# A change to a kernel

A Trainium2 kernel in Tile. Each change is traced through the code before it is run; then its result is given, and at the end why.

## The inputs

From the reference program:

~~~python
D_MODEL = 1024
BATCH = 1
SEQ = 1024
DEPTH = 1
GDN_HEADS = 4
GDN_HEAD_DIM = 128
GDN_WIDTH = GDN_HEADS * GDN_HEAD_DIM
GDN_CONV = 4
GDN_CHUNK = 64
DIL_HEADS = 8
DIL_HEAD_DIM = 64
DIL_WIDTH = DIL_HEADS * DIL_HEAD_DIM
DIL_PATTERNS = ((128, 1), (512, 4), (2048, 16))
BAND_BLOCK = 128
MIX_WIDTH = GDN_WIDTH + DIL_WIDTH
IN_COLS = 3 * GDN_WIDTH + GDN_WIDTH + 2 * GDN_HEADS + 3 * DIL_WIDTH
D_FF = 2816
FFN_CONV = 3
EPS = 1e-6
kernel_name = "hymba_gdn_dilated_convffn"
_drawn_inputs = setup_inputs
def setup_inputs(seed: int = 0) -> dict:
    key = jax.random.key(seed)
    ks = jax.random.split(key, 14)
    f32 = jnp.float32
    x = jax.random.normal(ks[0], (BATCH, SEQ, D_MODEL), f32)
    norm1_w = 1.0 + 0.02 * jax.random.normal(ks[1], (DEPTH, D_MODEL), f32)
    w_in = jax.random.normal(ks[2], (DEPTH, D_MODEL, IN_COLS), f32) * D_MODEL ** -0.5
    conv_qkv_w = jax.random.normal(ks[3], (DEPTH, GDN_CONV, 3 * GDN_WIDTH), f32) * GDN_CONV ** -0.5
    a_log = jnp.log(jax.random.uniform(ks[4], (DEPTH, GDN_HEADS), f32, 1.0, 16.0))
    dt = jnp.exp(jax.random.uniform(ks[5], (DEPTH, GDN_HEADS), f32, math.log(1e-3), math.log(1e-1)))
    dt_bias = dt + jnp.log(-jnp.expm1(-dt))
    gdn_norm_w = 1.0 + 0.02 * jax.random.normal(ks[6], (DEPTH, GDN_HEAD_DIM), f32)
    w_out = jax.random.normal(ks[7], (DEPTH, MIX_WIDTH, D_MODEL), f32) * MIX_WIDTH ** -0.5
    norm2_w = 1.0 + 0.02 * jax.random.normal(ks[8], (DEPTH, D_MODEL), f32)
    w_up = jax.random.normal(ks[9], (DEPTH, D_MODEL, 2 * D_FF), f32) * D_MODEL ** -0.5
    ffn_conv_w = jax.random.normal(ks[10], (DEPTH, FFN_CONV, 2 * D_FF), f32) * FFN_CONV ** -0.5
    w_down = jax.random.normal(ks[11], (DEPTH, D_FF, D_MODEL), f32) * D_FF ** -0.5
    final_norm_w = 1.0 + 0.02 * jax.random.normal(ks[12], (D_MODEL,), f32)
    return {"x": x, "norm1_w": norm1_w, "w_in": w_in, "conv_qkv_w": conv_qkv_w,
            "a_log": a_log, "dt_bias": dt_bias, "gdn_norm_w": gdn_norm_w, "w_out": w_out,
            "norm2_w": norm2_w, "w_up": w_up, "ffn_conv_w": ffn_conv_w, "w_down": w_down,
            "final_norm_w": final_norm_w}
def setup_inputs(seed=0):
    import zlib
    import numpy as np
    out = dict(_drawn_inputs(seed))
    spreads = {}
    factors = {'norm1_w': 3.633, 'gdn_norm_w': 6.476, 'norm2_w': 12.03, 'final_norm_w': 8.342}
    for name, (base, spread) in spreads.items():
        noise = np.random.default_rng([zlib.crc32(name.encode()), seed]).standard_normal(out[name].shape)
        drawn = base * np.exp(spread * noise) if base else spread * noise
        out[name] = __import__('jax').numpy.asarray(drawn.astype(out[name].dtype))
    for name, factor in factors.items():
        out[name] = (out[name] * factor).astype(out[name].dtype)
    return out
~~~

## The kernel

This version passes the check below. Parts that the changes do not touch are left out, as marked.

~~~python
import numpy as np
from contextlib import ExitStack
import concourse.bass as bass
import concourse.tile as tile
from concourse import mybir
F32 = mybir.dt.float32
F32R = mybir.dt.float32r
AF = mybir.ActivationFunctionType
OP = mybir.AluOpType
AX = mybir.AxisListType
PSUM = bass.MemoryType.PSUM
DRAM = bass.MemoryType.DRAM
P = 128
S = 1024
KT = 8
H = 4
NCH = 8
FT = 22
NEG = -1.0e30
EPS = 1e-6
SLOTS = {"kT": 2, "kU": 2, "dv": 2, "dw": 2, "kt": 4, "uy": 5, "qa": 4, "ev": 2, "go": 2, "Xa": 7, "Xb": 9}
TURNS = {"kT*": ("kT", "kU"), "dv*": ("dv", "dw"), "X": ("Xa",) * 7 + ("Xb",) * 9}
HTAGS = ("kU", "kU", "dw", "dw", "kt", "kt", "kt", "kt", "uy", "uy", "uy", "uy", "uy", "qa", "qa", "qa", "qa",
         "ev", "ev", "go", "go") + ("Xa",) * 7
R1TAGS = ("kU", "kt", "qa", "uy", "kt", "qa", "uy", "ev", "kU", "dw", "uy")
R2TAGS = ("kt", "kt", "uy", "uy", "qa", "qa", "ev", "go", "go", "dw", "Xa")
PTAGS = ("Xb",) * 9 + ("Xa",) * 2
TOKEN = "pe"
SLACK = 3.0
HOP = 0.5
MSLACK = 1.0
DENSE = ([("k", 3), ("a", 0, 0), ("a", 0, 1)] + [(c, h) for h in range(4) for c in "qv"] + [("a", 0, 2)]
         + [("a", p, i) for p in (1, 2, 3) for i in range(3)] + [("z", h) for h in range(4)])
class Weave:
    def __init__(self):
        self.pe = 0.0
        self.free = {}
        self.ready = {}
        self.made = {}
        self.used = {}
        self.rings = {}
        self.streams = []
        self.done = set()
    def add(self, level, gen):
        self.streams.append([self.pe, level, len(self.streams), gen])
    def slot(self, tile, tag, bufs):
        ring = self.rings.setdefault(tag, [])
        name = tile.tensor.name
        self.ready[name] = self.used.get(ring[-bufs], 0.0) if len(ring) >= bufs else 0.0
        ring.append(name)
        return tile
    def slot_free(self, tag, bufs):
        ring = self.rings.get(tag, [])
        return self.used.get(ring[-bufs], 0.0) - self.pe if len(ring) >= bufs else 0.0
    def account(self, engine, us, outs, ins, lag):
        names = [a.tensor.name for a in outs + ins]
        free = max(self.free.get(engine, 0.0), self.pe)
        t = max([free] + [d.get(n, 0.0) for n in names for d in (self.ready, self.made)]) + us
        self.free[engine] = free + us
        for n in names:
            self.used[n] = max(self.used.get(n, 0.0), t + lag)
        for a in outs:
            self.ready[a.tensor.name] = t + lag
    def product(self, us, out, *ins):
        names = [a.tensor.name for a in ins] + [out.tensor.name]
        self.pe = max([self.pe] + [self.ready.get(n, 0.0) for n in names]) + us
        for n in names:
            self.used[n] = max(self.used.get(n, 0.0), self.pe + 0.25)
        self.made[out.tensor.name] = self.pe + 0.25
    def need(self, *tiles, slack=0.0):
        return max([0.0] + [self.ready.get(t.tensor.name, 0.0) for t in tiles]) - self.pe + slack
    def until(self, name):
        while name not in self.done:
            yield 0.3
    def run(self):
# ... lines 76 to 91 left out
class Engine:
    def __init__(self, wv, eng, name, fixed, per, lag=0.28):
        self.args = wv, eng, name, fixed, per, lag
    def __getattr__(self, op):
        wv, eng, name, fixed, per, lag = self.args
        def call(*a, **kw):
            aps = [x for x in a + tuple(kw.values()) if hasattr(x, "tensor")]
            acc = [kw["accum_out"]] if "accum_out" in kw else []
            n = float(np.prod(aps[0].shape[1:]))
            us = 0.3 + 0.165 * n if kw.get("op") == OP.pow else fixed + per * n
            wv.account(name, us, aps[:1] + acc, aps[1:], lag)
            return getattr(eng, op)(*a, **kw)
        return call
def hybrid_layer(tc, I, out):
    nc = tc.nc
    wv = Weave()
    ve = Engine(wv, nc.vector, "vector", 0.07, 0.00105)
    ac = Engine(wv, nc.scalar, "scalar", 0.12, 0.00085)
    po_ = Engine(wv, nc.gpsimd, "gpsimd", 0.15, 0.0021)
    sy = Engine(wv, nc.sync, "sync", 0.05, 0.00142, 2.2)
    es = ExitStack()
    cp = es.enter_context(tc.tile_pool(name="cp", bufs=1))
    wp = es.enter_context(tc.tile_pool(name="wp", bufs=1))
    lp = es.enter_context(tc.tile_pool(name="lp", bufs=1))
    sp = es.enter_context(tc.tile_pool(name="sp", bufs=1))
    pp_ = es.enter_context(tc.tile_pool(name="pp", bufs=2, space=PSUM))
    dp = es.enter_context(tc.tile_pool(name="dp", bufs=1, space=DRAM))
    def tile_(pool, shape, dt, name, tag, bufs):
        return wv.slot(pool.tile(list(shape), dt, name=name, tag=tag, bufs=bufs), tag, bufs)
    turns = {}
    def A(name, tag, dt=F32, shape=(P, 1024)):
        if tag in TURNS:
            i = turns[tag] = turns.get(tag, -1) + 1
            tag = TURNS[tag][i % len(TURNS[tag])]
        return tile_(lp, shape, dt, name, tag, SLOTS[tag])
    def X(name, dt=F32R):
        return A(name, "X", dt)
    def const(name, shape, src=None):
        t = cp.tile(list(shape), F32, name=name)
        if src is not None:
            sy.dma_start(t, src)
        return t
    order = mybir.DependencyInfo(mybir.DependencyClass.NoSync, mybir.DependencyReason.DATA)
    def after(inst, anchor):
        tc.add_manual_dep(inst.ins, anchor.ins.name, order, reason="keeps a slot free until it is needed")
    def mm(dst, lhs, rhs, us, start=True, stop=True, **kw):
        tc.stamp_issue_order_token(nc.tensor.matmul(dst, lhs, rhs, start=start, stop=stop, **kw).ins, TOKEN)
        wv.product(us, dst, lhs, rhs)
    def tp(dst, src):
        tc.stamp_issue_order_token(nc.tensor.transpose(dst, src, ident).ins, TOKEN)
        wv.product(0.11, dst, src)
    def mm3(dst, lhs, rhs, first, last, **kw):
        us = 0.2135 * rhs[0].shape[-1] / 512
        mm(dst, lhs[0], rhs[0], us, first, False, **kw)
        mm(dst, lhs[0], rhs[1], us, False, False, **kw)
        mm(dst, lhs[1], rhs[0], us, False, last, **kw)
    def split(src, hi, lo):
        ac.activation(hi, src, AF.Copy)
        ve.tensor_tensor(lo, src, hi.bitcast(F32), op=OP.subtract)
    def weight(src, n=1024):
        st = tile_(wp, [P, n], F32, "wst", "wst", 2)
        sy.dma_start(st, src)
        hi = tile_(wp, [P, n], F32R, "whi", "whi", 2)
        lo = tile_(wp, [P, n], F32R, "wlo", "wlo", 2)
        split(st, hi, lo)
        return hi, lo
    def wk(src):
        return [t.rearrange("p (k m) -> p k m", k=KT) for t in weight(src)]
    n1 = const("n1", [P, KT], I["n1"])
    ident = const("ident", [P, P], I["ident"])
    mhalf = const("mhalf", [P, NCH])
    ve.memset(mhalf, -0.5)
    phalf = const("phalf", [P, NCH])
    ve.memset(phalf, 0.5)
    def rsqrt(dst, src, n):
        po_.tensor_tensor(dst, src, mhalf[:, :n], op=OP.pow)
    mixer = dp.tile([8, P, S], F32, name="mixer")
    mdram = dp.tile([H, 32, 1024], F32, name="mdram")
    xdram = dp.tile([H, 32, 1024], F32, name="xdram")
    xtdram = dp.tile([H, 32, 1024], F32, name="xtdram")
    apark = dp.tile([4, 3, P, S], F32, name="apark")
    qpark = dp.tile([H, P, S], F32, name="qpark")
    atpark = dp.tile([H, P, S], F32, name="atpark")
    xpark = dp.tile([KT, P, S], F32, name="xpark")
    upark = dp.tile([FT, P, S], F32, name="upark")
    def bank(tag, name="ps"):
        return tile_(pp_, (P, 512), F32, name, tag, 2)
    def next_bank(tag, *tiles):
        while max(wv.need(*tiles), wv.slot_free(tag, 2)) > 0:
            yield max(wv.need(*tiles), wv.slot_free(tag, 2))
        return bank(tag)
    def half(i):
        return slice(i * 512, i * 512 + 512)
    def v8(t):
        return t.rearrange("p (c t) -> p c t", c=NCH)
    xs, xts = [], []
    acc = A("acc", "go")
    wk0 = []
    for k in range(KT):
        if k % 2 == 0:
            wst = tile_(wp, [P, 2, 384], F32, "wst", "wst", 2)
            sy.dma_start(wst, I["w0"][k // 2])
        xt = A("xt", ("kT*", "dv*")[k % 2])
        xts.append(xt)
        sy.dma_start(xt, I["xT"][k * P:(k + 1) * P, :])
        if k % 2 == 0:
            whi, wlo = [A(nm, "uy", F32R, (P, 2, 384)) if k < 4 else A(nm, "kt", F32R, (P, 2, 384))
                        for nm in ("whi", "wlo")]
            split(wst, whi, wlo)
            wk0.append((whi, wlo))
        hi = X("xhi")
        lo = X("xlo")
        ac.activation(hi, xt, AF.Copy, scale=n1[:, k:k + 1])
        ve.scalar_tensor_tensor(lo, xt, n1[:, k:k + 1], hi.bitcast(F32), op0=OP.mult, op1=OP.subtract)
        xs.append((hi, lo))
        sq = A("sq", "qa")
        ac.activation(sq, xt, AF.Square)
        if k == 0:
            sq0 = sq
        elif k == 1:
            po_.tensor_tensor(acc, sq0, sq, op=OP.add)
        else:
            po_.tensor_tensor(acc, acc, sq, op=OP.add)
    ones = const("ones", [P, 8])
    ve.memset(ones, 1.0)
    tri = tile_(sp, [P, P], F32, "tri", "r0", 1)
    sy.dma_start(tri, I["tri"])
    sel = const("sel", [P, 8], I["sel"])
    gcw = const("gcw", [P, 12, 4], I["gcw"])
    gnw = const("gnw", [P, 1], I["gnw"])
    alog = const("alog", [P, H], bass.AP(tensor=I["a_log"].tensor, offset=I["a_log"].offset, ap=[[0, P], [1, H]]))
    dtb = const("dtb", [P, H], bass.AP(tensor=I["dt_bias"].tensor, offset=I["dt_bias"].offset, ap=[[0, P], [1, H]]))
    gw2 = const("gw2", [P, 1])
    ve.tensor_scalar(gw2, gnw, 0.5, None, op0=OP.mult)
    wba = tile_(sp, [P, KT, 32], F32, "wba", "t1", 3)
    po_.memset(wba, 0.0)
    sy.dma_start(wba[:, :, :8], I["wba"])
    ve.tensor_tensor(wba[:, :, :8], wba[:, :, :8], n1[:, :, None].to_broadcast([P, KT, 8]), op=OP.mult)
    barow = A("barow", "go")
    pst = [bank(t) for t in ("hf", "asc", "ch") for _ in range(2)]
    def first():
        for k in range(KT):
            w = wk0[k // 2]
            for i in range(6):
                yield wv.need(*xs[k], *w)
                m, h = divmod(i, 2)
                wm = [t[:, k % 2, m * P:(m + 1) * P] for t in w]
                mm3(pst[i], wm, [t[:, half(h)] for t in xs[k]], k == 0, k == KT - 1)
        wv.done.add("first")
    rst = const("rst", [P, NCH])
    rstdB = const("rstdB", [P, S])
    def norms():
        ssp = yield from next_bank("atr", acc)
        for c in range(NCH):
            mm(ssp[:, c:c + 1], acc[:, c * P:(c + 1) * P], ones[:, :1], 0.215)
        ve.tensor_scalar(rst, ssp[:, :NCH], 1.0 / 1024, EPS, op0=OP.mult, op1=OP.add)
        rsqrt(rst, rst, NCH)
        yield wv.need(rst)
        for h in range(2):
            pb = yield from next_bank("atr")
            for c in range(4):
                i = 4 * h + c
                tp(pb[:, c * P:(c + 1) * P], rst[:, i:i + 1].to_broadcast([P, P]))
            ve.tensor_copy(rstdB[:, half(h)], pb)
        wv.done.add("norms")
    beta = sp.tile([P, NCH, H], F32, name="beta")
    gc = sp.tile([P, NCH, H], F32, name="gc")
    ngam = sp.tile([P, NCH, H], F32, name="ngam")
    def gates():
        yield from wv.until("norms")
        for h in range(2):
            pt = yield from next_bank("atr", wba, xts[-1])
            for k in range(KT):
                o = 32 * (k % 4)
                mm(pt[o:o + 32], wba[:, k, :], xts[k][:, half(h)], 0.3, k < 4, k >= 4, tile_position=(0, o))
            ac.activation(barow[:, half(h)], pt, AF.Copy)
        pt = yield from next_bank("atr", barow)
        for c in range(NCH):
            mm(pt[:, c * 8:(c + 1) * 8], barow[:, c * P:(c + 1) * P], sel, 0.215)
        ba = sp.tile([P, NCH, 8], F32, name="ba")
        ve.tensor_tensor(ba, pt[:, :64].rearrange("p (c j) -> p c j", c=NCH),
                                rst[:, :, None].to_broadcast([P, NCH, 8]), op=OP.mult)
        ac.activation(beta, ba[:, :, :H], AF.Exp, scale=-1.0)
        ve.tensor_scalar(beta, beta, 1.0, None, op0=OP.add)
        ve.reciprocal(beta, beta)
        zt = sp.tile([P, NCH, H], F32, name="zt")
        ve.tensor_tensor(zt, ba[:, :, H:], dtb[:, None, :].to_broadcast([P, NCH, H]), op=OP.add)
        az = sp.tile([P, NCH, H], F32, name="az")
        ac.activation(az, zt, AF.Abs)
        ac.activation(az, az, AF.Exp, scale=-1.0)
        ac.activation(az, az, AF.Ln, bias=1.0)
        ve.scalar_tensor_tensor(az, zt, 0.0, az, op0=OP.max, op1=OP.add)
        ea = sp.tile([P, H], F32, name="ea")
        ac.activation(ea, alog, AF.Exp)
        g = sp.tile([P, NCH, H], F32, name="g")
        ve.scalar_tensor_tensor(g, az, -1.0, ea[:, None, :].to_broadcast([P, NCH, H]), op0=OP.mult,
                                       op1=OP.mult)
        pt = yield from next_bank("atr", g)
        mm(pt[:, :NCH * H], tri, g.rearrange("p c h -> p (c h)"), 0.215)
        ve.tensor_copy(gc, pt[:, :NCH * H].rearrange("p (c h) -> p c h", c=NCH))
        ac.activation(ngam, gc, AF.Exp)
        ve.tensor_scalar(ngam, ngam, -1.0, None, op0=OP.mult)
        wv.done.add("gates")
    def scaled(pair, name, by_class=False, tag="ev"):
        t = A(name, tag)
        for h in range(2):
            sl = half(h)
            if by_class:
                ve.tensor_tensor(t[:, sl].rearrange("p (n c u) -> p n u c", n=4, c=4),
                                        pair[h].rearrange("p (n u c) -> p n u c", n=4, c=4),
                                        rstdB[:, sl].rearrange("p (n u c) -> p n u c", n=4, c=4), op=OP.mult)
            else:
                ve.tensor_tensor(t[:, sl], pair[h], rstdB[:, sl], op=OP.mult)
        return t
    def conv_silu2(pair, j, name, tag):
        xr = scaled(pair, "xr") if isinstance(pair, list) else pair
        y = A(name, tag)
        ac.activation(y, xr, AF.Copy, scale=gcw[:, j, 3:4])
        for d in (1, 2, 3):
            ve.scalar_tensor_tensor(y[:, d:], xr[:, :S - d], gcw[:, j, 3 - d:4 - d], y[:, d:],
                                           op0=OP.mult, op1=OP.add)
        ac.activation(xr, y, AF.Tanh, scale=0.5)
        ve.scalar_tensor_tensor(y, xr, 1.0, y, op0=OP.add, op1=OP.mult)
        return y
    def silu2(pair, name):
        xr = scaled(pair, "xr")
        y = A(name, "ev")
        ac.activation(y, xr, AF.Tanh, scale=0.5)
        ve.scalar_tensor_tensor(y, y, 1.0, xr, op0=OP.add, op1=OP.mult)
        return y
    def small(name, bufs=2):
        return tile_(sp, (P, NCH), F32, name, name, bufs)
    G = [dict() for _ in range(H)]
    T = {}
    gated = {}
    def first_keys():
        xr = [scaled(pst[2 * h:2 * h + 2], "xr", tag=("ev", "ev", "qa")[h]) for h in range(3)]
        for h in range(3):
            T["k", h] = conv_silu2(xr[h], 4 + h, "kT", "kT*")
            wv.add(3, kprep(h))
            yield wv.need(T["k", h])
    def dense():
        yield from wv.until("first")
        yield from wv.until("norms")
        wv.add(2, first_keys())
        nxt = None
        for i, col in enumerate(DENSE):
            kind, h = col[:2]
            if kind == "z":
                yield from wv.until(("o", h))
            w = nxt or wk(I["wi"][i])
            if i + 1 < len(DENSE):
                nxt = wk(I["wi"][i + 1])
            pair = []
            for hh in range(2):
                pt = bank("hf")
                yield wv.need(pt, *w)
                for k in range(KT):
                    mm3(pt, [t[:, k, :] for t in w], [t[:, half(hh)] for t in xs[k]], k == 0, k == KT - 1)
                    yield 0.0
                pair.append(pt)
            if kind == "k":
                T["k", h] = conv_silu2(pair, 4 + h, "kT", "kT*")
                wv.add(3, kprep(h))
            elif kind == "q":
                q = conv_silu2(pair, h, "qT", "qa")
                wv.add(4, qprep(h, q))
            elif kind == "v":
                v = conv_silu2(pair, 8 + h, "vT", "qa")
                wv.add(4, vprep(h, v))
            elif kind == "z":
                og = gated[h] = A("og", "kT*")
                sy.dma_start(og, mixer[h])
                ve.tensor_tensor(og, og, silu2(pair, "zz"), op=OP.mult)
            else:
                sy.dma_start(apark[h, col[2]], scaled(pair, "aqkv", True))
                wv.done.add(col)
        wv.done.add("dense")
    def tokens(src, dst, scale=None, ss=None):
        for hh in range(2):
            pt = yield from next_bank("atr", src)
            for c in range(4):
                i = 4 * hh + c
                tp(pt[:, c * P:(c + 1) * P], src[:, i * P:(i + 1) * P])
            if dst is not None and scale is None:
                ac.activation(dst[:, half(hh)], pt, AF.Copy)
            for c in range(4):
                i = 4 * hh + c
                if scale is not None:
                    ac.activation(dst[:, i * P:(i + 1) * P], pt[:, c * P:(c + 1) * P], AF.Copy,
                                         scale=scale[:, i:i + 1])
                if ss is not None:
                    sq = tile_(sp, [P, P], F32, "sq", "osq", 1)
                    ac.activation(sq, pt[:, c * P:(c + 1) * P], AF.Square, accum_out=ss[:, i:i + 1])
        return dst
    def kprep(h):
        d = G[h]
        kT = T["k", h]
        yield from wv.until("gates")
        yield wv.need(gc)
        dec = A("dec", ("dv", "dw")[h % 2])
        gend = small("gend")
        gel = small("gel")
        for hh in range(2):
            c0 = 4 * hh
            pg = yield from next_bank("atr")
            for c in range(4):
                tp(pg[:, c * P:(c + 1) * P], gc[:, c0 + c, h:h + 1].to_broadcast([P, P]))
            pv = pg.rearrange("p (c t) -> p c t", c=4)
            gcb = gc[:, c0:c0 + 4, h:h + 1]
            ve.tensor_tensor(v8(dec)[:, c0:c0 + 4, :], pv, gcb.to_broadcast([P, 4, P]), op=OP.subtract)
            ve.tensor_copy(gel[:, c0:c0 + 4], pv[:, :, P - 1])
        po_.affine_select(v8(dec), v8(dec), pattern=[[0, NCH], [1, P]], compare_op=OP.is_ge, fill=NEG,
                                base=0, channel_multiplier=-1)
        ve.tensor_tensor(gend, gel, gc[:, :, h], op=OP.subtract)
        ac.activation(dec, dec, AF.Exp)
        eg = small("eg")
        ac.activation(eg, gend, AF.Exp)
        ge = small("ge", 4)
        ac.activation(ge, gel, AF.Exp)
        yield wv.need(kT, slack=SLACK)
        ssk = small("ssk")
        d["ktok"] = yield from tokens(kT, A("ktok", "kt"), None, ssk)
        ve.tensor_scalar(ssk, ssk, 4.0 * EPS, None, op0=OP.add)
        nk = small("nk", 4)
        po_.tensor_tensor(nk, ssk, phalf, op=OP.pow)
        bp = small("bp", 4)
        ve.reciprocal(bp, ssk)
        ve.tensor_tensor(bp, bp, beta[:, :, h], op=OP.mult)
        ke = small("ke", 4)
        ve.tensor_tensor(ke, bp, eg, op=OP.mult)
        ve.tensor_scalar(nk, nk, 0.5, None, op0=OP.mult)
        um = A("um", "uy", shape=(P, NCH, P))
        for c0 in range(0, NCH, 4):
            pt = yield from next_bank("atr")
            for c in range(4):
                cs = slice((c0 + c) * P, (c0 + c + 1) * P)
                mm(pt[:, c * P:(c + 1) * P], kT[:, cs], kT[:, cs], 0.215)
            for c in range(4):
                i = c0 + c
                ve.scalar_tensor_tensor(um[:, i, :], pt[:, c * P:(c + 1) * P], bp[:, i:i + 1],
                                               dec[:, i * P:(i + 1) * P], op0=OP.mult, op1=OP.mult)
        md = mdram[h].rearrange("(c r) (j i) -> r j c i", r=4, j=32)
        for r in range(4):
            b = slice(32 * r, 32 * r + 32)
            sy.dma_start(md[r], um[b, :, b])
        d.update(kT=kT, dec=dec, ge=ge, nk=nk, bp=bp, ke=ke, um=um)
        wv.done.add(("k", h))
        if all(("k", i) in wv.done for i in range(H)):
            forward_sub()
    def qprep(h, qT):
        d = G[h]
        yield from wv.until(("k", h))
        yield wv.need(qT, slack=SLACK)
        ssq = small("ssq")
        yield from tokens(qT, None, None, ssq)
        ve.tensor_scalar(ssq, ssq, 128.0, 512.0 * EPS, op0=OP.mult, op1=OP.add)
        rq = small("rq", 4)
        rsqrt(rq, ssq, NCH)
        at = A("at", "qa", shape=(P, NCH, P))
        for c0 in range(0, NCH, 4):
            pt = yield from next_bank("atr")
            for c in range(4):
                cs = slice((c0 + c) * P, (c0 + c + 1) * P)
                mm(pt[:, c * P:(c + 1) * P], d["kT"][:, cs], qT[:, cs], 0.215)
            for c in range(4):
                i = c0 + c
                ve.scalar_tensor_tensor(at[:, i, :], pt[:, c * P:(c + 1) * P], d["bp"][:, i:i + 1],
                                               d["dec"][:, i * P:(i + 1) * P], op0=OP.mult, op1=OP.mult)
        sy.dma_start(atpark[h], at.rearrange("p c t -> p (c t)"))
        gq = small("gq", 4)
        ve.scalar_tensor_tensor(gq, ngam[:, :, h], -1.0, rq, op0=OP.mult, op1=OP.mult)
        sy.dma_start(qpark[h], qT)
        d.update(rq=rq, gq=gq)
        wv.done.add(("q", h))
    def vprep(h, vT):
        yield from wv.until(("q", h))
        yield wv.need(vT, slack=SLACK)
        G[h]["vtok"] = yield from tokens(vT, A("vtok", ("dv", "dw")[h % 2]), G[h]["nk"])
        wv.done.add(("v", h))
    def forward_sub():
        mt_t = A("mt", "go")
# ... lines 474 to 477 left out
        tmp = tile_(sp, [P, 256], F32, "tmp", "t1", 3)
        po_.memset(xi, 0.0)
        po_.affine_select(xi, xi, pattern=[[1, 32], [-1, 32]], compare_op=OP.not_equal, fill=1.0, base=0,
                                channel_multiplier=0)
        for j in range(31):
            ni, ncol = 31 - j, j + 1
            tv = tmp[:, :ni * ncol].rearrange("p (i c) -> p i c", i=ni)
            ve.tensor_tensor(tv, mt[:, j, j + 1:, None].to_broadcast([P, ni, ncol]),
                                    xi[:, j, None, :ncol].to_broadcast([P, ni, ncol]), op=OP.mult)
            ve.tensor_tensor(xi[:, j + 1:, :ncol], xi[:, j + 1:, :ncol], tv, op=OP.subtract)
        ve.tensor_copy(mt, xi.rearrange("p i c -> p c i"))
        sy.dma_start(xtdram.rearrange("h p f -> (h p) f"), mt_t)
        anchor = sy.dma_start(xdram.rearrange("h p f -> (h p) f"), xi_t)
        for p in range(2):
            wv.add(2, merge(p, anchor))
    def merge(pair, anchor):
        tag = ("asc", "ch")[pair]
        yield wv.need(xdram)
        hs2 = (2 * pair, 2 * pair + 1)
        yts = [G[h].pop("um") for h in hs2]
        x64 = A("x64", "go", shape=(P, 2, NCH, 64))
        after(po_.memset(x64, 0.0), anchor)
        xd = xdram[2 * pair:2 * pair + 2].rearrange("h (c r) (i j) -> r i (h c) j", r=4, i=32)
        for r in range(4):
            b, o = slice(32 * r, 32 * r + 32), 32 * (r % 2)
            sy.dma_start(x64[b, :, :, o:o + 32].rearrange("p h c j -> p (h c) j"), xd[r])
        for e in range(2):
            xtd = xtdram[hs2[e]].rearrange("(c r) (j i) -> r j c i", r=4, j=32)
            for r in range(4):
                b = slice(32 * r, 32 * r + 32)
                sy.dma_start(yts[e][b, :, b], xtd[r])
        halves = [(slice(64 * p, 64 * p + 32), slice(64 * p + 32, 64 * p + 64)) for p in range(2)]
        w1p = bank(tag)
        yield wv.need(w1p, x64, *yts, slack=18.0)
        w1v = w1p.rearrange("p (h c j) -> p h c j", h=2, c=NCH)
        w1 = tile_(sp, [P, 2, NCH, 32], F32, "w1", "t2", 2)
        for e in range(2):
            for c in range(NCH):
                for a, b in halves:
                    mm(w1v[b, e, c, :], yts[e][a, c, b], x64[a, e, c, 0:32], 0.03)
        for b, op in ((halves[0][1], True), (halves[1][1], False)):
            if op:
                ac.activation(w1[b], w1v[b], AF.Copy)
            else:
                ve.tensor_copy(w1[b], w1v[b])
        y1p = bank(tag)
        yield wv.need(y1p, w1, slack=MSLACK)
        y1v = y1p.rearrange("p (h c j) -> p h c j", h=2, c=NCH)
        for e in range(2):
            for c in range(NCH):
                for a, b in halves:
                    mm(y1v[a, e, c, :], w1[b, e, c, :], yts[e][b, c, b], 0.03)
                b = halves[0][1]
                mm(y1v[b, e, c, :], yts[e][b, c, b], w1[b, e, c, :], 0.03)
        for a, b in halves:
            for e in range(2):
                ac.activation(yts[e][a, :, b], y1v[a, e], AF.Copy, scale=-1.0)
        ve.tensor_scalar(x64[32:64, :, :, 0:32], y1v[32:64], -1.0, None, op0=OP.mult)
        lo, up = slice(0, 64), slice(64, 128)
        w2p = [bank(tag) for _ in range(2)]
        yield wv.need(*w2p, x64, *yts, slack=MSLACK)
        w2 = []
        for e in range(2):
            w2v = w2p[e].rearrange("p (c j) -> p c j", c=NCH)
            for c in range(NCH):
                mm(w2v[up, c, :], yts[e][lo, c, up], x64[lo, e, c, :], 0.11)
            w2.append(tile_(sp, [P, NCH, 64], F32, "w2", "t2", 2))
            if e == 0:
                ac.activation(w2[e][up], w2v[up], AF.Copy)
            else:
                ve.tensor_copy(w2[e][up], w2v[up])
        for e in range(2):
            y2p = bank(tag)
            yield wv.need(y2p, w2[e], slack=MSLACK)
            y2v = y2p.rearrange("p (c j) -> p c j", c=NCH)
            for c in range(NCH):
                mm(y2v[lo, c, :], w2[e][up, c, :], yts[e][up, c, up], 0.11)
            if e == 0:
                ac.activation(yts[e][lo, :, up], y2v[lo], AF.Copy, scale=-1.0)
            else:
                ve.tensor_scalar(yts[e][lo, :, up], y2v[lo], -1.0, None, op0=OP.mult)
            G[hs2[e]]["yt"] = yts[e]
            wv.done.add(("m", hs2[e]))
    def chain_load(h, s):
        t = A("qat", "go" if s == 1 and h < 2 else "qa", shape=(P, 2, 512))
        sy.dma_start(t[:, 0, :], qpark[h][:, half(s)])
        sy.dma_start(t[:, 1, :], atpark[h][:, half(s)])
        return t
    ct = []
    def chain(h):
        for i in range(H):
            yield from wv.until(("m", i))
            yield from wv.until(("v", i))
        d = G[h]
        kT, ktok, vtok, yt, ge, rq, gq, ke = [d[n] for n in ("kT", "ktok", "vtok", "yt", "ge", "rq", "gq", "ke")]
        if not ct:
            ct.append(A("ct", "uy", shape=(P, 8, P)))
        sts = ct[0][:, 2 * h:2 * h + 2, :]
        qa = chain_load(h, 0)
        ps = bank(("asc", "ch")[h // 2])
        ms = small("ms", 4)
        tg = str(h)
        st = None
        for c in range(NCH):
            cs = slice(c * P, (c + 1) * P)
            if c == 2 and h < 2:
                qb = chain_load(h, 1)
            if c == 3 and h >= 2:
                yield from wv.until(("c", h - 2, 3))
                qb = chain_load(h, 1)
            if c == 4:
                qa = qb
            qT, at = [qa[:, i, (c % 4) * P:(c % 4 + 1) * P] for i in range(2)]
            if c == 0:
                r = vtok[:, cs]
                yield wv.need(ps, vtok, yt)
            else:
                yield wv.need(ps, st, slack=HOP)
                mm(ps[:, 0:P], kT[:, cs], st, 0.215)
                r = tile_(sp, [P, P], F32, "r", "r" + tg, 1)
                ve.scalar_tensor_tensor(r, ps[:, 0:P], ngam[:, c, h:h + 1], vtok[:, cs], op0=OP.mult, op1=OP.add)
                yield wv.need(r, slack=HOP)
            mm(ps[:, P:2 * P], yt[:, c, :], r, 0.215)
            w = tile_(sp, [P, P], F32, "w", "w" + tg, 1)
            if c < NCH - 1:
                wke = tile_(sp, [P, P], F32, "wke", "r" + tg, 1)
                ve.tensor_scalar(wke, ps[:, P:2 * P], ke[:, c:c + 1], None, op0=OP.mult)
            ac.activation(w, ps[:, P:2 * P], AF.Copy)
            if c < NCH - 1:
                yield wv.need(wke, slack=HOP)
                mm(ps[:, 2 * P:3 * P], ktok[:, cs], wke, 0.215)
                sn = sts[:, c % 2, :]
                if c == 0:
                    ve.tensor_copy(sn, ps[:, 2 * P:3 * P])
                else:
                    ve.scalar_tensor_tensor(sn, st, ge[:, c:c + 1], ps[:, 2 * P:3 * P], op0=OP.mult, op1=OP.add)
            yield wv.need(w, qa, slack=HOP)
            po = yield from next_bank("atr")
            if c:
                mm(po[:, P:2 * P], qT, st, 0.215)
            mm(po[:, :P], at, w, 0.215)
            ac.activation(vtok[:, cs], po[:, :P], AF.Copy, scale=rq[:, c:c + 1])
            if c:
                ve.scalar_tensor_tensor(vtok[:, cs], po[:, P:2 * P], gq[:, c:c + 1], vtok[:, cs], op0=OP.mult,
# ... lines 622 to 625 left out
            ac.activation(osq, vtok[:, cs], AF.Square, accum_out=ms[:, c:c + 1])
            wv.done.add(("c", h, c))
        ve.tensor_scalar(ms, ms, 1.0 / 128, EPS, op0=OP.mult, op1=OP.add)
        rsqrt(ms, ms, NCH)
        po_.tensor_tensor(v8(vtok), v8(vtok), ms[:, :, None].to_broadcast([P, NCH, P]), op=OP.mult)
        wv.add(1, finish(h, vtok))
    def finish(h, osb):
        for hh in range(2):
            pt = yield from next_bank("atr", osb)
            for c in range(4):
                i = 4 * hh + c
                tp(pt[:, c * P:(c + 1) * P], osb[:, i * P:(i + 1) * P])
            ot = tile_(sp, [P, 512], F32, "ot", "t2", 2)
            ac.activation(ot, pt, AF.Copy, scale=gw2)
            sy.dma_start(mixer[h][:, half(hh)], ot)
        wv.done.add(("o", h))
    def by_block(t):
        return t.rearrange("p (n c u) -> p n c u", n=NCH, c=4)
    def att_load(pi):
        qT, kT, vT = [A(nm, "uy") for nm in ("qT", "kT", "vT")]
        for i, t in ((2, vT), (0, qT), (1, kT)):
            sy.dma_start(t, apark[pi, i])
        return qT, kT, vT
    def att_values(vT):
        vn, vc = A("vn", "kt"), A("vc", "kt")
        for hh in range(2):
            pt = bank("atr")
            yield wv.need(pt, vT)
            for c in range(4):
                i = 4 * hh + c
                tp(pt[:, c * P:(c + 1) * P], vT[:, i * P:(i + 1) * P])
            ac.activation(vn[:, half(hh)], pt, AF.Copy)
        for c in range(4):
            for n in range(4):
# ... lines 660 to 662 left out
    HALVES = (slice(0, 64), slice(64, 128))
    def attention():
        for h in range(H):
            yield from wv.until(("o", h))
        mks = [A("mk", "go") for _ in range(2)]
        sy.dma_start(mks[0], I["mk"][0])
        sy.dma_start(mks[1], I["mk"][1])
        yield from wv.until(("a", 0, 2))
        qkv = att_load(0)
        cur = qkv[:2] + (yield from att_values(qkv[2]))
        queue = []
        def mask(n):
            i, o, step, w, m = {0: (0, 128, 352, 128, 2), 1: (1, 0, 128, 128, 3), 2: (1, 384, 128, 128, 3),
                                3: (0, 608, 128, 128, 3)}.get(n, (0, 0, 480 - 32 * n, 256, 2))
            t = mks[i]
            return bass.AP(tensor=t.tensor, offset=t.offset + o, ap=[t.ap[0], [step, m], [1, w]]), m
        def scores(it):
            n, q, k, nb = it["n"], it["q"], it["k"], it["nb"]
            pss = [bank("asc") for _ in range(2)]
            yield wv.need(*pss, q, k)
            k0 = max(n - 1, 0) * P
            n1_, n2_ = (n + 1) * P - k0, P * nb
            wd = n1_ + n2_
            for e, er in enumerate(HALVES):
                mm(pss[e][:, :n1_], q[er, n * P:(n + 1) * P], k[er, k0:k0 + n1_], 0.0009 * n1_)
            for c in range(4):
                o = slice(32 * c, 32 * c + 32)
                for e, er in enumerate(HALVES):
                    mm(pss[e][o, n1_:wd].rearrange("p (n u) -> p n u", u=32), q[er, n * P + 32 * c:n * P + 32 * c + 32],
                       by_block(k)[er, :4 * nb, c, :], 0.00025 * n2_, tile_position=(64 * e, 32 * c))
            sm = A("sm", "dv*", shape=(P, 2, 512))
            mn = tile_(sp, [P, 2], F32, "mx", "mx", 4)
            mv, m = mask(n)
            for e in range(2):
                ve.tensor_tensor_reduce(out=sm[:, e, :wd].rearrange("p (a b) -> p a b", a=m),
                                        in0=pss[e][:, :wd].rearrange("p (a b) -> p a b", a=m), in1=mv, scale=-0.125,
                                        scalar=-NEG, op0=OP.add, op1=OP.min, accum_out=mn[:, e:e + 1])
            for e in range(2):
# ... lines 701 to 703 left out
        def turn(it):
            sm, wd, n1_ = it["sm"], it["wd"], it["n1"]
            it["pt"] = []
            for e in range(2):
                pt = tile_(sp, [P, 256], F32, "pt", "t1", 3)
                it["pt"].append(pt)
                pp = bank("atr")
                yield wv.need(pp, sm)
                for i in range(wd // P):
                    tp(pp[:, i * P:(i + 1) * P], sm[:, e, i * P:(i + 1) * P])
                ve.tensor_copy(pt[:, :n1_], pp[:, :n1_])
                ac.activation(it["pb"][e][:, it["u"]].rearrange("p b t -> p (b t)"), pp[:, n1_:wd], AF.Copy)
        def values(it):
            u = it["u"]
            yield wv.need(it["po"], *it["pt"])
            for i in range(it["n1"] // P):
                for e, er in enumerate(HALVES):
                    mm(it["po"][er, u * P:(u + 1) * P], v8(it["vn"])[:, it["k0"] // P + i, er],
                       it["pt"][e][:, i * P:(i + 1) * P], 0.12, u == 0 and i == 0, False, skip_group_check=True)
# ... lines 723 to 777 left out
        for pi in range(4):
            q, k, vn, vc = cur
            den = sp.tile([P, NCH, 2], F32, name="den", tag="den", bufs=2)
# ... lines 781 to 794 left out
        for _ in range(4):
# ... lines 796 to 799 left out
    MORDER = (0, 4, 1, 5, 2, 6, 3, 7)
    def load_residual(m):
        x1[m] = A("x1", "kT")
        sy.dma_start(x1[m], I["xT"][m * P:(m + 1) * P, :])
# ... lines 804 to 859 left out
    B = {n: [None] * 4 for n in ("B11", "B21", "B22", "T1", "T2", "T3", "T4")}
    hcount = [0]
    def block(name, tag):
        t = A(name, tag, F32R, (P, 2, 512))
        return t[:, 0, :], t[:, 1, :]
    def hblock(name, i):
        b = B[name][i] = block(name, HTAGS[hcount[0]])
        hcount[0] += 1
        return b
    def split_block(b, src):
        ac.activation(b[0], src, AF.Copy)
        ve.tensor_tensor(b[1], src, b[0].bitcast(F32), op=OP.subtract)
# ... lines 872 to 882 left out
        ac.activation(t, x1[m], AF.Copy, scale=n2[:, m:m + 1])
# ... lines 884 to 898 left out
    def rms2():
# ... lines 900 to 903 left out
        rs = sp.tile([P, NCH], F32, name="rs")
# ... lines 905 to 913 left out
    W = {}
    raws = {}
    def load_up(n):
        raws[n] = []
        for gu in range(2):
            t = tile_(wp, [P, 1024], F32, "wst", "wst" if gu == 0 or n == 0 else "whi", 2)
            sy.dma_start(t, I["wu"][n, gu])
            raws[n].append(t)
# ... lines 922 to 948 left out
    def up_first():
        load_up(0)
        up_weights(0, ("A11", "S1"))
    PRODUCTS = {"P1": ("A11", "B11"), "P2": ("A12", "B21"), "P3": ("S4", "B22"), "P4": ("A22", "T4"),
                "P5": ("S1", "T1"), "P6": ("S2", "T2"), "P7": ("S3", "T3")}
    def up_product(n, name, pt, first=True, last=True):
        wn, hn = PRODUCTS[name]
        w = W[n][wn]
        for k in range(4):
            yield wv.need(pt, w[0], w[1], *B[hn][k][:2])
            mm3(pt, [t[:, k * P:(k + 1) * P] for t in w[:2]], B[hn][k][:2], first and k == 0, last and k == 3,
                skip_group_check=True)
# ... lines 961 to 988 left out
        def rest():
            yield from up_product(n, "P3", pc, False)
            ve.tensor_tensor(xg[:, half(1)], u2, pc, op=OP.add)
            del W[n]
            up_tail(n, xg, xu)
        if n == 0:
            yield from wv.until("rms2")
        ve.tensor_tensor(xu, xu, rstdB, op=OP.mult)
# ... lines 997 to 999 left out
        for gu, xr in ((1, xu), (0, xg)):
# ... lines 1001 to 1011 left out
        ve.tensor_tensor(yg, yg, yu, op=OP.mult)
        sy.dma_start(upark[n], yg)
    UORDER = ("A11", "S1", "S2", "S3", "A12", "S4", "A22")
# ... lines 1015 to 1029 left out
    HT = FT // 2
# ... lines 1031 to 1034 left out
    LAST = 5
    def raw_tile(name, tag, src, n=2):
        t = tile_(wp, [P, n, 512], F32, name, tag, 2)
        sy.dma_start(t, src)
        return t
    def wd_rows(j, mg):
        v = I["wd"].rearrange("(e j p) c -> j p e c", e=2, p=P)
        return v[j, :, :, mg * 512:mg * 512 + 512]
    def acts(name, tag, j, hh):
        t = A(name, tag, shape=(P, 2, 512))
        sy.dma_start(t, upark.rearrange("(e j) p t -> j p e t", e=2)[j, :, :, half(hh)])
        return t
    def split_pair(src):
        hi, lo = [], []
        for d in (hi, lo):
            d.append(A("pr", PTAGS[pcount[0] % len(PTAGS)], F32R, (P, 2, 512)))
            pcount[0] += 1
        split_block((hi[0], lo[0]), src)
        return [(hi[0][:, i, :], lo[0][:, i, :]) for i in range(2)]
    def split_one(src, tag=None):
        if tag is None:
            tag = PTAGS[pcount[0] % len(PTAGS)]
            pcount[0] += 1
        t = A("pr", tag, F32R, (P, 2, 512))
        b = t[:, 0, :], t[:, 1, :]
        split_block(b, src)
        return b
# ... lines 1062 to 1092 left out
    def load_x1(mg, hh):
        for m in range(4 * mg, 4 * mg + 4):
            if not hh:
                x1h[m] = A("x1h", ("kT", "kT", "dv", "dv", "Xa", "Xa", "Xa", "Xa")[m])
            sy.dma_start(x1h[m][:, half(hh)], xpark[m][:, half(hh)])
    def down(pd, i, op, sl, first, last_):
        (whi, wlo), (hhi, hlo) = op
        c = slice(i * P, (i + 1) * P)
        mm3(pd[:, sl], (whi[:, c], wlo[:, c]), (hhi[:, sl], hlo[:, sl]), first, last_, skip_group_check=True)
    def part(m, hh, sl):
        return slice(512 * hh + sl.start, 512 * hh + sl.stop)
    def add_to(pd, m, hh, sl):
        x = x1h[m][:, part(m, hh, sl)]
        ve.tensor_tensor(x, x, pd[:, sl], op=OP.add)
    def complete(m, hh, sl):
        sp_ = part(m, hh, sl)
        x = x1h[m][:, sp_]
        sq = tile_(sp, [P, 512], F32, "sq3", "t2", 2)
        ac.activation(sq[:, sl] if m else rstdB[:, sp_], x, AF.Square)
        if m:
            ve.tensor_tensor(rstdB[:, sp_], rstdB[:, sp_], sq[:, sl], op=OP.add)
    def final_norm(hh, sl, tags, between=None):
# ... lines 1115 to 1131 left out
    STEPS = [(s_, j) for s_ in range(4) for j in range(HT)]
    XLOADS = {6: (0, 0), 12: (1, 0), 14: (0, 1), 16: (1, 1)}
    ADDS = (((0, 0), (0, 0)), ((0, 1), (1, 1)), ((1, 1), (0, 1)))
# ... lines 1135 to 1163 left out
        def last_product(i, sl):
            for j in range(HT - LAST, HT):
                down(pa[i], i, ops[3, j][0], sl, False, j == HT - 1)
            add_to(pa[i], 4 + i, 0, sl)
            complete(4 + i, 0, sl)
# ... lines 1169 to 1195 left out
    def tile_of(c):
        return w[:, c:c + 128].reshape(8, 128, 128).transpose(1, 0, 2).reshape(128, 1024)
    wi = np.stack([tile_of(c) for c in cols])
    w0 = np.concatenate([w[:, c:c + 128] for c in (512, 640, 768)], axis=1)
    w0 = w0.reshape(4, 2, 128, 384).transpose(0, 2, 1, 3)
# ... lines 1201 to 1207 left out
    mult = ((d >= 0) & (d <= 128)).astype(int) + ((d >= 0) & (d % 4 == 0)).astype(int)
# ... lines 1209 to 1232 left out
def kernel(**inputs):
    import concourse.bacc as bacc
    from concourse.bass_utils import run_bass_kernel_spmd
    arrays = host_inputs(inputs)
    nc = bacc.Bacc("TRN2", target_bir_lowering=False, num_devices=1)
    I = {n: nc.dram_tensor(f"in_{n}", a.shape, mybir.dt.from_np(a.dtype), kind="ExternalInput").ap()
         for n, a in arrays.items()}
    out = nc.dram_tensor("out_xT", (1024, S), F32, kind="ExternalOutput").ap()
    with tile.TileContext(nc, schedule_with_timeline_sim=True) as tc:
        hybrid_layer(tc, I, out)
    r = run_bass_kernel_spmd(nc, [{f"in_{n}": a for n, a in arrays.items()}], core_ids=[0])
    return np.ascontiguousarray(r.results[0]["out_xT"].T).reshape(1, S, 1024)
~~~

## The check

Each version is built for the chip and then run in the instruction-level simulator with its race detector on. The run must end, and the outputs must be finite and agree with the reference within bounds. A version can fail by a data race, a semaphore race, a deadlock, NaN or inf, wrong values, a read of memory that it has not written, or a refusal by the build. The simulator fills memory that was never written with NaN and refuses most reads of bytes that still belong to an earlier tile. Tile gives a tile its slot at its first write; tiles of one tag take their slots in the order in which the code first writes them, while other ready work may be reordered; a deadlock over slots is found when the kernel is built.

## Change 1, to the kernel above

~~~diff
--- before.py
+++ after.py
@@ -158,7 +158,6 @@
     def wk(src):
         return [t.rearrange("p (k m) -> p k m", k=KT) for t in weight(src)]
     n1 = const("n1", [P, KT], I["n1"])
-    ident = const("ident", [P, P], I["ident"])
     mhalf = const("mhalf", [P, NCH])
     ve.memset(mhalf, -0.5)
     phalf = const("phalf", [P, NCH])
@@ -187,31 +186,50 @@
     xs, xts = [], []
     acc = A("acc", "go")
     wk0 = []
+    def split_x(xt, k, sl):
+        hi, lo = xs[k]
+        ac.activation(hi[:, sl], xt[:, sl], AF.Copy, scale=n1[:, k:k + 1])
+        ve.scalar_tensor_tensor(lo[:, sl], xt[:, sl], n1[:, k:k + 1], hi[:, sl].bitcast(F32), op0=OP.mult,
+                                op1=OP.subtract)
+    warm = tile_(sp, [P, P], F32, "warm", "r1", 1)
+    ve.memset(warm, 1.0)
+    wbank = bank("atr", "warm")
+    for _ in range(18):
+        mm(wbank[:, :P], warm, warm, 0.3)
     for k in range(KT):
+        xt = A("xt", ("kT*", "dv*")[k % 2])
+        xts.append(xt)
         if k % 2 == 0:
             wst = tile_(wp, [P, 2, 384], F32, "wst", "wst", 2)
-            sy.dma_start(wst, I["w0"][k // 2])
-        xt = A("xt", ("kT*", "dv*")[k % 2])
-        xts.append(xt)
-        sy.dma_start(xt, I["xT"][k * P:(k + 1) * P, :])
-        if k % 2 == 0:
             whi, wlo = [A(nm, "uy", F32R, (P, 2, 384)) if k < 4 else A(nm, "kt", F32R, (P, 2, 384))
                         for nm in ("whi", "wlo")]
-            split(wst, whi, wlo)
             wk0.append((whi, wlo))
-        hi = X("xhi")
-        lo = X("xlo")
-        ac.activation(hi, xt, AF.Copy, scale=n1[:, k:k + 1])
-        ve.scalar_tensor_tensor(lo, xt, n1[:, k:k + 1], hi.bitcast(F32), op0=OP.mult, op1=OP.subtract)
-        xs.append((hi, lo))
+        xs.append((X("xhi"), X("xlo")))
+        if k == 0:
+            sy.dma_start(wst[:, 0, :], I["w0"][0, :, 0])
+            for h in range(2):
+                sy.dma_start(xt[:, half(h)], I["xT"][:P, half(h)])
+            sy.dma_start(wst[:, 1, :], I["w0"][0, :, 1])
+            split(wst[:, 0, :], whi[:, 0, :], wlo[:, 0, :])
+            for h in range(2):
+                split_x(xt, 0, half(h))
+            split(wst[:, 1, :], whi[:, 1, :], wlo[:, 1, :])
+        else:
+            if k % 2 == 0:
+                sy.dma_start(wst, I["w0"][k // 2])
+            sy.dma_start(xt, I["xT"][k * P:(k + 1) * P, :])
+            if k % 2 == 0:
+                split(wst, whi, wlo)
+            split_x(xt, k, slice(0, S))
         sq = A("sq", "qa")
         ac.activation(sq, xt, AF.Square)
         if k == 0:
             sq0 = sq
         elif k == 1:
-            po_.tensor_tensor(acc, sq0, sq, op=OP.add)
+            ve.tensor_tensor(acc, sq0, sq, op=OP.add)
         else:
-            po_.tensor_tensor(acc, acc, sq, op=OP.add)
+            ve.tensor_tensor(acc, acc, sq, op=OP.add)
+    ident = const("ident", [P, P], I["ident"])
     ones = const("ones", [P, 8])
     ve.memset(ones, 1.0)
     tri = tile_(sp, [P, P], F32, "tri", "r0", 1)
@@ -232,7 +250,7 @@
     def first():
         for k in range(KT):
             w = wk0[k // 2]
-            for i in range(6):
+            for i in range(6) if k else (0, 2, 4, 1, 3, 5):
                 yield wv.need(*xs[k], *w)
                 m, h = divmod(i, 2)
                 wm = [t[:, k % 2, m * P:(m + 1) * P] for t in w]
@@ -244,8 +262,11 @@
         ssp = yield from next_bank("atr", acc)
         for c in range(NCH):
             mm(ssp[:, c:c + 1], acc[:, c * P:(c + 1) * P], ones[:, :1], 0.215)
+            if c % 2:
+                yield 0.4
         ve.tensor_scalar(rst, ssp[:, :NCH], 1.0 / 1024, EPS, op0=OP.mult, op1=OP.add)
         rsqrt(rst, rst, NCH)
+        wv.done.add("rst")
         yield wv.need(rst)
         for h in range(2):
             pb = yield from next_bank("atr")
@@ -257,8 +278,8 @@
     beta = sp.tile([P, NCH, H], F32, name="beta")
     gc = sp.tile([P, NCH, H], F32, name="gc")
     ngam = sp.tile([P, NCH, H], F32, name="ngam")
+    ngc = sp.tile([P, NCH, H], F32, name="ngc")
     def gates():
-        yield from wv.until("norms")
         for h in range(2):
             pt = yield from next_bank("atr", wba, xts[-1])
             for k in range(KT):
@@ -268,6 +289,7 @@
         pt = yield from next_bank("atr", barow)
         for c in range(NCH):
             mm(pt[:, c * 8:(c + 1) * 8], barow[:, c * P:(c + 1) * P], sel, 0.215)
+        yield from wv.until("rst")
         ba = sp.tile([P, NCH, 8], F32, name="ba")
         ve.tensor_tensor(ba, pt[:, :64].rearrange("p (c j) -> p c j", c=NCH),
                                 rst[:, :, None].to_broadcast([P, NCH, 8]), op=OP.mult)
@@ -289,6 +311,7 @@
         pt = yield from next_bank("atr", g)
         mm(pt[:, :NCH * H], tri, g.rearrange("p c h -> p (c h)"), 0.215)
         ve.tensor_copy(gc, pt[:, :NCH * H].rearrange("p (c h) -> p c h", c=NCH))
+        ve.tensor_scalar(ngc, gc, -1.0, None, op0=OP.mult)
         ac.activation(ngam, gc, AF.Exp)
         ve.tensor_scalar(ngam, ngam, -1.0, None, op0=OP.mult)
         wv.done.add("gates")
@@ -303,13 +326,16 @@
             else:
                 ve.tensor_tensor(t[:, sl], pair[h], rstdB[:, sl], op=OP.mult)
         return t
-    def conv_silu2(pair, j, name, tag):
+    def conv_silu(pair, j, name, tag):
         xr = scaled(pair, "xr") if isinstance(pair, list) else pair
         y = A(name, tag)
         ac.activation(y, xr, AF.Copy, scale=gcw[:, j, 3:4])
         for d in (1, 2, 3):
             ve.scalar_tensor_tensor(y[:, d:], xr[:, :S - d], gcw[:, j, 3 - d:4 - d], y[:, d:],
                                            op0=OP.mult, op1=OP.add)
+        if j // 4 != 1:
+            ac.activation(y, y, AF.Silu)
+            return y
         ac.activation(xr, y, AF.Tanh, scale=0.5)
         ve.scalar_tensor_tensor(y, xr, 1.0, y, op0=OP.add, op1=OP.mult)
         return y
@@ -327,7 +353,7 @@
     def first_keys():
         xr = [scaled(pst[2 * h:2 * h + 2], "xr", tag=("ev", "ev", "qa")[h]) for h in range(3)]
         for h in range(3):
-            T["k", h] = conv_silu2(xr[h], 4 + h, "kT", "kT*")
+            T["k", h] = conv_silu(xr[h], 4 + h, "kT", "kT*")
             wv.add(3, kprep(h))
             yield wv.need(T["k", h])
     def dense():
@@ -351,13 +377,13 @@
                     yield 0.0
                 pair.append(pt)
             if kind == "k":
-                T["k", h] = conv_silu2(pair, 4 + h, "kT", "kT*")
+                T["k", h] = conv_silu(pair, 4 + h, "kT", "kT*")
                 wv.add(3, kprep(h))
             elif kind == "q":
-                q = conv_silu2(pair, h, "qT", "qa")
+                q = conv_silu(pair, h, "qT", "qa")
                 wv.add(4, qprep(h, q))
             elif kind == "v":
-                v = conv_silu2(pair, 8 + h, "vT", "qa")
+                v = conv_silu(pair, 8 + h, "vT", "qa")
                 wv.add(4, vprep(h, v))
             elif kind == "z":
                 og = gated[h] = A("og", "kT*")
@@ -398,13 +424,12 @@
             for c in range(4):
                 tp(pg[:, c * P:(c + 1) * P], gc[:, c0 + c, h:h + 1].to_broadcast([P, P]))
             pv = pg.rearrange("p (c t) -> p c t", c=4)
-            gcb = gc[:, c0:c0 + 4, h:h + 1]
-            ve.tensor_tensor(v8(dec)[:, c0:c0 + 4, :], pv, gcb.to_broadcast([P, 4, P]), op=OP.subtract)
+            for c in range(4):
+                ac.activation(v8(dec)[:, c0 + c, :], pv[:, c, :], AF.Exp, bias=ngc[:, c0 + c, h:h + 1])
             ve.tensor_copy(gel[:, c0:c0 + 4], pv[:, :, P - 1])
-        po_.affine_select(v8(dec), v8(dec), pattern=[[0, NCH], [1, P]], compare_op=OP.is_ge, fill=NEG,
+        po_.affine_select(v8(dec), v8(dec), pattern=[[0, NCH], [1, P]], compare_op=OP.is_ge, fill=0.0,
                                 base=0, channel_multiplier=-1)
         ve.tensor_tensor(gend, gel, gc[:, :, h], op=OP.subtract)
-        ac.activation(dec, dec, AF.Exp)
         eg = small("eg")
         ac.activation(eg, gend, AF.Exp)
         ge = small("ge", 4)
@@ -420,7 +445,6 @@
         ve.tensor_tensor(bp, bp, beta[:, :, h], op=OP.mult)
         ke = small("ke", 4)
         ve.tensor_tensor(ke, bp, eg, op=OP.mult)
-        ve.tensor_scalar(nk, nk, 0.5, None, op0=OP.mult)
         um = A("um", "uy", shape=(P, NCH, P))
         for c0 in range(0, NCH, 4):
             pt = yield from next_bank("atr")
@@ -445,7 +469,7 @@
         yield wv.need(qT, slack=SLACK)
         ssq = small("ssq")
         yield from tokens(qT, None, None, ssq)
-        ve.tensor_scalar(ssq, ssq, 128.0, 512.0 * EPS, op0=OP.mult, op1=OP.add)
+        ve.tensor_scalar(ssq, ssq, 128.0, 128.0 * EPS, op0=OP.mult, op1=OP.add)
         rq = small("rq", 4)
         rsqrt(rq, ssq, NCH)
         at = A("at", "qa", shape=(P, NCH, P))
~~~

### Trace

1. The diff, hunk by hunk.
 - `ident` const load moves from before `mhalf` to after the x loop.
 - Prologue: `split_x`; a `warm` tile (tag `r1`, 512 bytes) and `wbank` (PSUM tag `atr`) with 18 products; loads for k = 0 in halves; tiles declared earlier in each trip; the sums into `acc` move from `po_` to `ve`.
 - `first`: product order 0,2,4,1,3,5 for k = 0.
 - `norms`: a yield every two products; a mark `rst`.
 - `ngc` [128,8,4] added; `gates` no longer waits for `norms`, but later for `rst`; `ngc = -gc`.
 - `conv_silu`: `AF.Silu` for q and v; callers renamed.
 - `kprep`: Exp straight from PSUM with bias `ngc`; affine_select fill 0.0 afterwards; the later Exp removed; the halving of `nk` removed.
 - `qprep`: eps constant 512 becomes 128.

2. Is `ident` read before it exists? Its reader is `tp`, called inside generators that run after the setup lines. The name is bound after the loop, before any `tp` call, and the DMA write is an earlier access that Tile orders. Closed.

3. Warm-up. `ve.memset(warm, 1.0)` writes all 128x128 fp32 before `mm(wbank[:, :P], warm, warm, 0.3)`; each product has start and stop set. Nobody reads `wbank`; its slot is one of two of `atr` and frees after product 18. `warm` holds `r1` until then; chain 1 asks for `r1` far later, with the same shape. Closed.

4. First trips. k = 0: `I["w0"][0, :, 0]` is [128,384] because host `w0` is (4,128,2,384) after its transpose; the destination `wst[:, 0, :]` matches. x comes in columns 0..511 and 512..1023, and `split_x` handles the same halves, hi before lo. Are both halves written before `Square` reads the whole `xt`? Both DMAs are traced earlier, so Tile orders them. k = 1 has no `wst` load and uses `whi[:, 1, :]` of pair 0, split at k = 0. k = 7: full slice 0..1024, pair 3 from k = 6. First writes per tag stay in declaration order: xt0 `kT`, xt1 `dv`, xt2 `kU`; `xhi` before `xlo`; `whi` before `wlo`. Closed.

5. `acc` on VectorE: k = 1 writes sq0+sq, k = 2..7 add in place, all SBUF fp32, legal. `sq` has tag `qa` with 4 slots: sq4 takes a slot after the k = 1 add. sq0 is read only at k = 1. No cycle.

6. `first`: six banks (`hf`, `asc`, `ch`, two each) each receive their own group; start is set by k == 0 for every i, in any order. 0,2,4,1,3,5 covers each index once. Closed.

7. Can the two `atr` slots lock between `norms` and `gates`? Take the worst interleaving: gates has written its third bank (barow products) and sits in `until("rst")`; norms then takes the other slot for `ssp`, its eight products finish, `tensor_scalar` reads it and it frees. `rst` is marked, and `ba` reads gates' bank. Meanwhile pb of `norms` takes the slot that `ssp` left, then the next after the copy into `rstdB`. The other order, `ssp` half filled when gates takes banks 1 and 2, rolls gates through the second slot because `ac.activation(barow...)` depends only on finished products. No cycle.

8. Does `gates` read `rst` before its value? `wv.done.add("rst")` follows both `tensor_scalar` and `rsqrt` in code, so `ba` is traced after them and Tile adds the wait on Pool's `pow`. Its xts reads start no later than before; `first_keys` still waits for `first` and `norms` before retaking `kT`. The lines of `run` are left out, so exact interleaving cannot be shown, but the constraint is only loosened for the reader. Closed on the printed lines.

9. Scales. j//4 is 0 for q (0..3), 1 for k (4..7), 2 for v (8..11). q is now plain: 128·ss + 128·EPS gives the same ratio as 128·4ss + 512·EPS with a doubled q, so `rq*q` is unchanged. v formerly carried 2·v·0.5·nk, now v·nk: equal. `nk` has only `vprep` as reader. `silu2` for z keeps its doubling and `gw2` its half. Values agree. `AF.Silu` is a function named in the Trainium skill on ScalarE activations, and the in-place write over `y` is elementwise.

10. `kprep` operands. `ngc[:, c0 + c, h:h + 1]` is [128,1] SBUF, written by `ve.tensor_scalar(ngc, gc, -1.0...)` before `gates` is marked, and `kprep` waits for that mark. `pv[:, c, :]` is PSUM, legal for ScalarE; the VectorE copy into `gel` from the same bank is serialised by Tile. Both trips, c0 = 0 and 4, fill all 8 chunks of `dec` before `affine_select`. Coverage is complete.

11. Are the values of that Exp finite? At partition j, column t the argument is gc[t] − gc[j]. Formerly `affine_select` with NEG replaced every t < j before `ac.activation(dec, dec, AF.Exp)`. Now the Exp sees t < j, where the argument is a sum of −g over t+1..j, hence positive. fp32 overflows above about 88.7.

12. Size of that sum. g = −exp(a_log)·softplus(z + dt_bias). exp(a_log) is uniform in 1..16. z is the normalised x times norm1_w (scaled by 3.633) against unit-variance columns, so its spread is about 3.6. dt_bias is about log dt, from −6.9 to −2.3. At the mean −4.6 the softplus averages about 0.26; times 8.5 gives about 2.2 per token, and over 127 tokens about 280. Even a mild head with a bias of −6.9 gives near 75; with four heads and eight chunks, some corner (j = 127, t = 0) passes 88.7 almost surely. exp(280) is inf in fp32; the Trainium skill on ScalarE says exp overflows far positive.

13. Does the fill close it? `fill=0.0` with t − j >= 0 removes those entries afterwards if the instruction truly selects, so `um` and `at` could stay finite. But `dec` has then already held inf as the output of an ACTIVATE, between Exp and select. The removed order of mask then Exp was the line that kept it finite. The check fails on inf, and its option covers inf on the way; only a check limited to final outputs would pass it.

14. Weighing: prologue, bank rotation, scales and operand legality close. The one finding is the unmasked Exp, which meets overflow on every schedule with these inputs. The forecast is inf in `dec` in `kprep`, with the remaining doubt whether a transient inf, later overwritten, is rejected.

Verdict before the run: it produces NaN or inf (chance of passing: 36 in 100).

### Result

The version produced NaN or inf.

~~~text
NonfiniteError: dt.float32@ps_501_set:[[512, 128], [1, 128]]_acted has 1689 nonfinite elements, 10.308837890625%
~~~

## Trying a fix

Steps 11 to 13 found this. The message names one 128 by 128 output of an ACTIVATE: 1689 of 16384 elements is 10.3 percent, matching one chunk's Exp in `kprep`. The exponent must be bounded before Exp; the later `fill=0.0` comes too late.

~~~diff
--- before.py
+++ after.py
@@ -279,5 +279,4 @@
     gc = sp.tile([P, NCH, H], F32, name="gc")
     ngam = sp.tile([P, NCH, H], F32, name="ngam")
-    ngc = sp.tile([P, NCH, H], F32, name="ngc")
     def gates():
         for h in range(2):
@@ -312,5 +311,4 @@
         mm(pt[:, :NCH * H], tri, g.rearrange("p c h -> p (c h)"), 0.215)
         ve.tensor_copy(gc, pt[:, :NCH * H].rearrange("p (c h) -> p c h", c=NCH))
-        ve.tensor_scalar(ngc, gc, -1.0, None, op0=OP.mult)
         ac.activation(ngam, gc, AF.Exp)
         ve.tensor_scalar(ngam, ngam, -1.0, None, op0=OP.mult)
@@ -426,6 +424,7 @@
             pv = pg.rearrange("p (c t) -> p c t", c=4)
             for c in range(4):
-                ac.activation(v8(dec)[:, c0 + c, :], pv[:, c, :], AF.Exp, bias=ngc[:, c0 + c, h:h + 1])
+                ac.activation(v8(dec)[:, c0 + c, :], pv[:, c, :], AF.Relu, scale=-1.0, bias=gc[:, c0 + c, h:h + 1])
             ve.tensor_copy(gel[:, c0:c0 + 4], pv[:, :, P - 1])
+        ac.activation(dec, dec, AF.Exp, scale=-1.0)
         po_.affine_select(v8(dec), v8(dec), pattern=[[0, NCH], [1, P]], compare_op=OP.is_ge, fill=0.0,
                                 base=0, channel_multiplier=-1)
~~~

For t >= j, `gc[j] - gc[t]` is not negative, so Relu keeps it and Exp with scale -1.0 gives the old decay. For t < j it becomes 0, Exp gives 1, and `affine_select` writes 0.0. ScalarE still reads PSUM directly, and no tile is added. The new risks are small: Relu with a column bias is new here. The use of `AF.Silu` for q and v, new in change 1, may lie behind the failure and weighs more. Chance of passing: 77 in 100.

The patched version passed the check.

The pass confirms that bounding the exponent before Exp clears the refusal, and the `AF.Silu` calls that the forecast feared also passed; the patched version was not run on a chip. It cures the fault and adds no ordering for its own sake. It gives up the single Exp from PSUM and `ngc`, and takes a second ScalarE pass over `dec`. No other printed Exp needs mending. The prologue hunks were not tested alone.

## Why change 1 failed

The deciding rule is that a nonfinite result of an activation is refused where it appears, even if a later instruction overwrites it. It comes from the message; the overflow follows from the code's arithmetic.

Before the change, `fill=NEG` stood between the subtraction and Exp, so the masked entries became 0.

On a chip exp would also overflow, which the Trainium skill's ScalarE page says happens far positive. `fill=0.0` would overwrite those entries if the select never uses them; that was not run.

The trace in hindsight. Steps 11 to 13 decided it, and they hold. Recounted: step 12's mean rate, 8.5 times about 0.26, gives 2.2 per token and 280 over 127 tokens; its figure near 75 for a bias of -6.9 also comes out at about that mean factor of 8.5.

Step 13's open doubt, whether an inf later overwritten by the fill is rejected, is settled: the activation's result is refused when it appears. Step 8 rested partly on `run`, left out, and steps 11 and 12 on `tri` forming a cumulative sum, filled in lines that are not printed. The patched version keeps the prologue, bank order, scales and Silu that steps 2 to 9 closed.

To carry over. When a change moves an Exp ahead of the mask that used to bound its argument, work out the largest argument in the region still unmasked and compare it with about 88.7; a fill applied afterwards does not stop the check from refusing the inf.
